# Bias-segment matmuls rebuilt on three stacked bf16 parts, and the group-combination matmuls merged over groups

A Trainium2 kernel in raw Bass, reviewed for correctness before it was run.

## The reference

~~~python
import jax, jax.numpy as jnp
from jax import lax
import numpy as np
D_MODEL = 1024
BATCH = 1
SEQ = 512
DEPTH = 1
HEAD_DIM = 64
A_GROUPS = ((128, 1), (512, 4), (2048, 16))
A_HEADS = 4
B_Q_HEADS = 8
B_KV_HEADS = 2
B_GROUP = B_Q_HEADS // B_KV_HEADS
B_WINDOW = 128
C_HEADS = 4
X_HEADS = 4
MEM_LEN = 256
D_FF = -(-8 * D_MODEL // (3 * 256)) * 256
NUM_BUCKETS = 32
MAX_DISTANCE = 2048
BLOCK = 128
N_A_BIAS = len(A_GROUPS) * A_HEADS
N_BIAS_HEADS = N_A_BIAS + B_Q_HEADS
FGATE_BIAS = 3.0
NEG_INF = -1e30
LN_EPS = 1e-5
ALPHA = (2 * DEPTH) ** 0.25
BETA = (8 * DEPTH) ** -0.25
IN_SPLITS = (
    len(A_GROUPS) * A_HEADS * HEAD_DIM,
    len(A_GROUPS) * A_HEADS * HEAD_DIM,
    len(A_GROUPS) * A_HEADS * HEAD_DIM,
    B_Q_HEADS * HEAD_DIM,
    B_KV_HEADS * HEAD_DIM,
    B_KV_HEADS * HEAD_DIM,
    C_HEADS * HEAD_DIM,
    C_HEADS * HEAD_DIM,
    C_HEADS * HEAD_DIM,
    C_HEADS,
    3 * D_MODEL,
)
IN_WIDTH = sum(IN_SPLITS)
SPLIT_POINTS = [int(p) for p in np.cumsum(IN_SPLITS)[:-1]]
kernel_name = "hybrid_dilated_swa_fox_deepnorm"
def layer_norm(x, g, b):
    xf = x.astype(jnp.float32)
    mu = jnp.mean(xf, axis=-1, keepdims=True)
    var = jnp.mean(jnp.square(xf - mu), axis=-1, keepdims=True)
    return ((xf - mu) * lax.rsqrt(var + LN_EPS) * g + b).astype(x.dtype)
def t5_bucket(dist):
    max_exact = NUM_BUCKETS // 2
    safe = np.maximum(dist, max_exact).astype(np.float32)
    large = max_exact + (np.log(safe / max_exact) / np.log(MAX_DISTANCE / max_exact)
                         * (NUM_BUCKETS - max_exact)).astype(np.int32)
    large = np.minimum(large, NUM_BUCKETS - 1)
    return np.where(dist < max_exact, dist, large).astype(np.int32)
def band_geometry(n_blocks, window, dilation):
    i = np.arange(BLOCK)[:, None]
    j = np.arange(2 * BLOCK)[None, :]
    delta = i + BLOCK - j
    band = (delta >= 0) & (delta <= window)
    k_abs = np.arange(n_blocks)[:, None, None] * BLOCK + j[None] - BLOCK
    mask = band[None] & (k_abs >= 0)
    buckets = t5_bucket(np.maximum(delta, 0) * dilation)
    return mask, buckets
def banded_attention(q, k, v, bias, mask, sinks=None):
    N, L, Hkv, G, dh = q.shape
    nb = mask.shape[0]
    pad = nb * BLOCK - L
    q = jnp.pad(q, ((0, 0), (0, pad), (0, 0), (0, 0), (0, 0)))
    k = jnp.pad(k, ((0, 0), (BLOCK, pad), (0, 0), (0, 0)))
    v = jnp.pad(v, ((0, 0), (BLOCK, pad), (0, 0), (0, 0)))
    qb = q.reshape(N, nb, BLOCK, Hkv, G, dh)
    kb = k.reshape(N, nb + 1, BLOCK, Hkv, dh)
    vb = v.reshape(N, nb + 1, BLOCK, Hkv, dh)
    kw = jnp.concatenate([kb[:, :-1], kb[:, 1:]], axis=2)
    vw = jnp.concatenate([vb[:, :-1], vb[:, 1:]], axis=2)
    s = jnp.einsum('nbqhgd,nbkhd->nbhgqk', qb, kw).astype(jnp.float32) + bias
    s = jnp.where(mask[None, :, None, None], s, NEG_INF)
    m = jnp.max(s, axis=-1, keepdims=True)
    if sinks is not None:
        sink = sinks.astype(jnp.float32)[None, None, :, :, None, None]
        m = jnp.maximum(m, sink)
    p = jnp.exp(s - m)
    denom = jnp.sum(p, axis=-1, keepdims=True)
    if sinks is not None:
        denom = denom + jnp.exp(sink - m)
    o = jnp.einsum('nbhgqk,nbkhd->nbqhgd', (p / denom).astype(v.dtype), vw)
    lse = (m + jnp.log(denom))[..., 0]
    o = o.reshape(N, nb * BLOCK, Hkv, G, dh)[:, :L]
    lse = lse.transpose(0, 1, 4, 2, 3).reshape(N, nb * BLOCK, Hkv, G)[:, :L]
    return o, lse
def dilated_attention(qa, ka, va, rel_bias):
    Bsz, S = qa.shape[:2]
    outs, lses = [], []
    for g, (window, dil) in enumerate(A_GROUPS):
        L = S // dil
        nb = -(-L // BLOCK)
        mask, buckets = band_geometry(nb, window // dil, dil)
        bias = rel_bias[buckets][..., g * A_HEADS:(g + 1) * A_HEADS].astype(jnp.float32)
        bias = bias.transpose(2, 0, 1)[:, None]
        def strided(t):
            return t.reshape(Bsz, L, dil, A_HEADS, HEAD_DIM).transpose(0, 2, 1, 3, 4).reshape(
                Bsz * dil, L, A_HEADS, HEAD_DIM)
        o, lse = banded_attention(strided(qa[:, :, g])[:, :, :, None], strided(ka[:, :, g]),
                                  strided(va[:, :, g]), bias, mask)
        o = o[:, :, :, 0].reshape(Bsz, dil, L, A_HEADS, HEAD_DIM).transpose(0, 2, 1, 3, 4)
        lse = lse[..., 0].reshape(Bsz, dil, L, A_HEADS).transpose(0, 2, 1, 3)
        outs.append(o.reshape(Bsz, S, A_HEADS, HEAD_DIM))
        lses.append(lse.reshape(Bsz, S, A_HEADS))
    o = jnp.stack(outs, axis=0)
    wts = jax.nn.softmax(jnp.stack(lses, axis=0), axis=0)
    o = jnp.einsum('gbsh,gbshd->bshd', wts.astype(o.dtype), o)
    return o.reshape(Bsz, S, A_HEADS * HEAD_DIM)
def window_gqa_with_sinks(qb, kb, vb, sinks, rel_bias):
    Bsz, S = qb.shape[:2]
    mask, buckets = band_geometry(S // BLOCK, B_WINDOW - 1, 1)
    bias = rel_bias[buckets][..., N_A_BIAS:N_BIAS_HEADS].astype(jnp.float32)
    bias = bias.transpose(2, 0, 1).reshape(B_KV_HEADS, B_GROUP, BLOCK, 2 * BLOCK)
    o, _ = banded_attention(qb, kb, vb, bias, mask, sinks)
    return o.reshape(Bsz, S, B_Q_HEADS * HEAD_DIM)
def forgetting_attention(qc, kc, vc, fgate_logit):
    Bsz, S, H, dh = qc.shape
    nb = S // BLOCK
    c = jnp.cumsum(jax.nn.log_sigmoid(fgate_logit.astype(jnp.float32)), axis=1)
    qblk = qc.reshape(Bsz, nb, BLOCK, H, dh).transpose(1, 0, 2, 3, 4)
    cblk = c.reshape(Bsz, nb, BLOCK, H).transpose(1, 0, 2, 3)
    c_k = c.transpose(0, 2, 1)
    kpos = jnp.arange(S)
    def one_block(args):
        q_i, c_i, blk = args
        s = jnp.einsum('bqhd,bkhd->bhqk', q_i, kc).astype(jnp.float32)
        s = s + c_i.transpose(0, 2, 1)[..., None] - c_k[:, :, None, :]
        qpos = blk * BLOCK + jnp.arange(BLOCK)
        s = jnp.where(kpos[None, :] <= qpos[:, None], s, NEG_INF)
        p = jax.nn.softmax(s, axis=-1)
        return jnp.einsum('bhqk,bkhd->bqhd', p.astype(vc.dtype), vc)
    o = lax.map(one_block, (qblk, cblk, jnp.arange(nb)))
    return o.transpose(1, 0, 2, 3, 4).reshape(Bsz, S, H * dh)
def hybrid_mixer(x, w_in, b_in, sinks, w_a, w_b, w_c, w_out, rel_bias):
    Bsz, S, _ = x.shape
    proj = x @ w_in + b_in
    qa, ka, va, qb, kb, vb, qc, kc, vc, fc, gates = jnp.split(proj, SPLIT_POINTS, axis=-1)
    scale = HEAD_DIM ** -0.5
    na = len(A_GROUPS)
    o_a = dilated_attention((qa * scale).reshape(Bsz, S, na, A_HEADS, HEAD_DIM),
                            ka.reshape(Bsz, S, na, A_HEADS, HEAD_DIM),
                            va.reshape(Bsz, S, na, A_HEADS, HEAD_DIM), rel_bias)
    o_b = window_gqa_with_sinks((qb * scale).reshape(Bsz, S, B_KV_HEADS, B_GROUP, HEAD_DIM),
                                kb.reshape(Bsz, S, B_KV_HEADS, HEAD_DIM),
                                vb.reshape(Bsz, S, B_KV_HEADS, HEAD_DIM),
                                sinks.reshape(B_KV_HEADS, B_GROUP), rel_bias)
    o_c = forgetting_attention((qc * scale).reshape(Bsz, S, C_HEADS, HEAD_DIM),
                               kc.reshape(Bsz, S, C_HEADS, HEAD_DIM),
                               vc.reshape(Bsz, S, C_HEADS, HEAD_DIM), fc)
    g = jax.nn.sigmoid(gates.astype(jnp.float32)).astype(x.dtype).reshape(Bsz, S, 3, D_MODEL)
    merged = g[:, :, 0] * (o_a @ w_a) + g[:, :, 1] * (o_b @ w_b) + g[:, :, 2] * (o_c @ w_c)
    return merged @ w_out
def memory_cross_attention(x, mem, w_q, w_kv, w_o):
    Bsz, S, _ = x.shape
    M = mem.shape[1]
    q = (x @ w_q).reshape(Bsz, S, X_HEADS, HEAD_DIM) * (HEAD_DIM ** -0.5)
    k, v = jnp.split(mem @ w_kv, 2, axis=-1)
    k = k.reshape(Bsz, M, X_HEADS, HEAD_DIM)
    v = v.reshape(Bsz, M, X_HEADS, HEAD_DIM)
    p = jax.nn.softmax(jnp.einsum('bshd,bmhd->bhsm', q, k).astype(jnp.float32), axis=-1)
    o = jnp.einsum('bhsm,bmhd->bshd', p.astype(v.dtype), v).reshape(Bsz, S, X_HEADS * HEAD_DIM)
    return o @ w_o
def swiglu(x, w_in, w_out):
    a, b = jnp.split(x @ w_in, 2, axis=-1)
    return (jax.nn.silu(a) * b) @ w_out
def setup_inputs(seed: int = 0) -> dict:
    key = jax.random.key(seed)
    ks = jax.random.split(key, 24)
    def nrm(k, shape, scale):
        return jax.random.normal(k, shape, jnp.float32) * scale
    offs = np.concatenate([[0], np.cumsum(IN_SPLITS)])
    col_scale = np.ones((IN_WIDTH,), np.float32)
    for idx in (2, 5, 8):
        col_scale[offs[idx]:offs[idx + 1]] = BETA
    bias_shift = np.zeros((IN_WIDTH,), np.float32)
    bias_shift[offs[9]:offs[10]] = FGATE_BIAS
    xkv_scale = np.concatenate([np.ones((X_HEADS * HEAD_DIM,), np.float32),
                                np.full((X_HEADS * HEAD_DIM,), BETA, np.float32)])
    wa_in = A_HEADS * HEAD_DIM
    wb_in = B_Q_HEADS * HEAD_DIM
    wc_in = C_HEADS * HEAD_DIM
    wx = X_HEADS * HEAD_DIM
    return {
        "x": nrm(ks[0], (BATCH, SEQ, D_MODEL), 1.0),
        "mem": nrm(ks[1], (BATCH, MEM_LEN, D_MODEL), 1.0),
        "w_in": nrm(ks[2], (DEPTH, D_MODEL, IN_WIDTH), D_MODEL ** -0.5) * jnp.asarray(col_scale),
        "b_in": nrm(ks[3], (DEPTH, IN_WIDTH), 0.02) + jnp.asarray(bias_shift),
        "attn_sinks": nrm(ks[4], (DEPTH, B_Q_HEADS), 0.5),
        "w_branch_a": nrm(ks[5], (DEPTH, wa_in, D_MODEL), wa_in ** -0.5 * BETA),
        "w_branch_b": nrm(ks[6], (DEPTH, wb_in, D_MODEL), wb_in ** -0.5 * BETA),
        "w_branch_c": nrm(ks[7], (DEPTH, wc_in, D_MODEL), wc_in ** -0.5 * BETA),
        "w_mix_out": nrm(ks[8], (DEPTH, D_MODEL, D_MODEL), D_MODEL ** -0.5 * BETA),
        "ln1_g": 1.0 + nrm(ks[9], (DEPTH, D_MODEL), 0.02),
        "ln1_b": nrm(ks[10], (DEPTH, D_MODEL), 0.02),
        "w_xq": nrm(ks[11], (DEPTH, D_MODEL, wx), D_MODEL ** -0.5),
        "w_xkv": nrm(ks[12], (DEPTH, D_MODEL, 2 * wx), D_MODEL ** -0.5) * jnp.asarray(xkv_scale),
        "w_xo": nrm(ks[13], (DEPTH, wx, D_MODEL), wx ** -0.5 * BETA),
        "ln2_g": 1.0 + nrm(ks[14], (DEPTH, D_MODEL), 0.02),
        "ln2_b": nrm(ks[15], (DEPTH, D_MODEL), 0.02),
        "w_ffn_in": nrm(ks[16], (DEPTH, D_MODEL, 2 * D_FF), D_MODEL ** -0.5 * BETA),
        "w_ffn_out": nrm(ks[17], (DEPTH, D_FF, D_MODEL), D_FF ** -0.5 * BETA),
        "ln3_g": 1.0 + nrm(ks[18], (DEPTH, D_MODEL), 0.02),
        "ln3_b": nrm(ks[19], (DEPTH, D_MODEL), 0.02),
        "rel_bias": nrm(ks[20], (NUM_BUCKETS, N_BIAS_HEADS), 0.5),
    }
def reference(x, mem, w_in, b_in, attn_sinks, w_branch_a, w_branch_b, w_branch_c, w_mix_out,
              ln1_g, ln1_b, w_xq, w_xkv, w_xo, ln2_g, ln2_b, w_ffn_in, w_ffn_out,
              ln3_g, ln3_b, rel_bias):
    for l in range(DEPTH):
        h = hybrid_mixer(x, w_in[l], b_in[l], attn_sinks[l], w_branch_a[l], w_branch_b[l],
                         w_branch_c[l], w_mix_out[l], rel_bias)
        x = layer_norm(ALPHA * x + h, ln1_g[l], ln1_b[l])
        h = memory_cross_attention(x, mem, w_xq[l], w_xkv[l], w_xo[l])
        x = layer_norm(ALPHA * x + h, ln2_g[l], ln2_b[l])
        h = swiglu(x, w_ffn_in[l], w_ffn_out[l])
        x = layer_norm(ALPHA * x + h, ln3_g[l], ln3_b[l])
    return x
_drawn_inputs = setup_inputs
def setup_inputs(seed=0):
    import zlib
    import numpy as np
    out = dict(_drawn_inputs(seed))
    spreads = {}
    factors = {'attn_sinks': 30.181,
     'w_branch_a': 3.544,
     'w_branch_b': 3.098,
     'ln1_g': 7.702,
     'ln1_b': 7.868,
     'ln2_g': 7.864,
     'ln2_b': 7.782,
     'ln3_g': 8.474,
     'ln3_b': 8.274,
     'rel_bias': 6.383}
    for name, (base, spread) in spreads.items():
        noise = np.random.default_rng([zlib.crc32(name.encode()), seed]).standard_normal(out[name].shape)
        drawn = base * np.exp(spread * noise) if base else spread * noise
        out[name] = __import__('jax').numpy.asarray(drawn.astype(out[name].dtype))
    for name, factor in factors.items():
        out[name] = (out[name] * factor).astype(out[name].dtype)
    return out
~~~

## The kernel before

This version passed the check below.

Parts that the change does not touch are left out, as marked.

~~~python
from contextlib import ExitStack
import numpy as np
import concourse.bass as bass
from concourse import mybir
from concourse.alu_op_type import AluOpType as ALU
F32 = mybir.dt.float32
F32R = mybir.dt.float32r
BF16 = mybir.dt.bfloat16
ACT = mybir.ActivationFunctionType
P = 128
D = 1024
SEQ = 512
MEM = 256
DH = 64
KT = D // P
TT = SEQ // P
N_AH, N_G = 4, 3
N_BH, N_BKV, N_CH, N_XH = 8, 2, 4, 4
D_FF = 2816
N_BIAS = N_G * N_AH + N_BH
N_BUCKETS, MAX_DIST = 32, 2048
ALPHA = 2.0 ** 0.25
LN_EPS = 1e-5
SCALE = DH ** -0.5
MASK = -1e30
HUGE = 3e38
# ... lines 27 to 29 left out
GATES = 3844
IN_W = GATES + 3 * D
VBC_N = 128 + 256 + 4
SEG1, SEG4, SEG16 = 3 * P - 1, 2 * P - 1, 2 * P - 1
SEG_N = SEG1 + SEG4 + SEG16
PT_SLOTS = 4
TAB_A_AFTER, TAB_B_AFTER = 7, 9
SEG_CUT = 448
ROW_COPIES = 16
LINE_PAD = 112
PAD_LINE = 488
HOLD_SMALL = 320
N_TAB_A = 3 * (P // ROW_COPIES)
N_TAB_ALL = N_TAB_A + P // ROW_COPIES
# ... lines 44 to 60 left out
T_QA, T_KA, T_KC, T_QB, T_N = 0, 6, 12, 16, 22
T_KB, T_QC, T_MASK, T_RECIP, T_WIDE = T_KA, T_KA + 2, T_KC + 2, T_QA + 2, T_QA + 4
OUT_TILES = [0, 1, T_QB, T_QB + 1, T_QB + 2, T_QB + 3, T_QC, T_QC + 1]
N_OUT_AB = 5
PV0 = 0
PV12 = 2
PQA = 6
PVBC = 18
PQB = 22
PG = 31
PM = 63
PKX = 71
PXQ = 73
PVX = 75
PXO = 77
PF = 79
PO = PF + 2 * (D_FF // P)
P_END = PO + D_FF // P
N_PAIR = D // 256
FF_T = D_FF // P
FF_PAIR = FF_T // 2
FRONT = ([("piece", 18), ("scores", 0), ("piece", 19), ("scores", 1), ("piece", 20), ("scores", 2), ("piece", 21),
          ("scores", 3), ("piece", 22), ("piece", 23), ("piece", 24), ("forward", 0), ("piece", 25), ("piece", 26),
          ("piece", 27), ("back", 0), ("piece", 28), ("piece", 29), ("turns", 0), ("piece", 30)])
AMID_SCORES = 24
GATE_AHEAD = 2
MIX_ORDER = [2, 3, 0, 1]
X_TURNS = [(0, 0), (1, 0), (0, 1), (1, 1), (2, 0), (2, 1), (3, 0), (3, 1)]
X_BANK = (2, 3, 4, 5, 6, 7, 2, 3)
BY_HALVES = (TT, TT + 1)
N_TAIL = 6
def band_at(t):
    return 0 if t == 0 else P + (t - 1) * 256
N_SELF = 12
N_GROUP_PAIRS = 22
C_AT = [0, 128, 384, 768]
C_SCORES_AT = [10, 12, 14, 16]
# ... lines 98 to 171 left out
def build_layer(nc, A, out):
    JOBS = make_jobs() + make_cross_jobs()
    SIDE = side_work(JOBS)
    N_JOB = len(JOBS)
# ... lines 176 to 206 left out
    N_ACC = len(acc_end)
    N_XACC = N_XH
    FIRST_X = N_ACC - N_XACC
    N_OUT = FIRST_X // 2
# ... lines 211 to 224 left out
    rows1 = nc.dram_tensor("rows1", (N_AH + N_BH, ROW_COPIES, SEG1), F32, kind="Internal")
    rows4 = nc.dram_tensor("rows4", (N_AH, ROW_COPIES, SEG4), F32, kind="Internal")
    rows16 = nc.dram_tensor("rows16", (N_AH, ROW_COPIES, SEG16), F32, kind="Internal")
    with ExitStack() as ctx:
        def sem(name):
            return ctx.enter_context(nc.semaphore(name))
        def sb(name, shape, dt=F32, stack=None):
            return (stack or ctx).enter_context(nc.sbuf_tensor(name, shape, dt))
# ... lines 233 to 284 left out
            sb("pad_vbc", [P, LINE_PAD], F32, st)
            tab1 = sb("tab1", [P, N_AH + N_BH, 256], F32, st)
            tab4 = sb("tab4", [P, N_AH, P], F32, st)
            tab16 = sb("tab16", [P, N_AH, P], F32, st)
            prob = sb("prob", [P, 4, 2048], F32, st)
            pt = sb("pt", [P, PT_SLOTS, 512], F32, st)
        causal = qk[:, T_MASK, :]
        with ExitStack() as st:
            sb("hold_qk", [P, T_N * SEQ + TT * 768 + TT * VBC_N + LINE_PAD], F32, st)
            mem_nat = sb("mem_nat", [P, 2, D], F32, st)
            sb("hold_tab", [P, (N_AH + N_BH) * 256 - 2 * D + 2 * N_AH * P], F32, st)
            x_nat = sb("x_nat", [P, TT, D], F32, st)
            one_hot = sb("one_hot", [N_BUCKETS, SEG_N], F32, st)
            seg_mask = sb("seg_mask", [N_BIAS, SEG_N], F32, st)
            seg_row = sb("seg_row", [N_BIAS, SEG_N], F32, st)
            b_rows = sb("b_rows", [54, P], F32, st)
            rel = sb("rel", [N_BUCKETS, N_BIAS], F32, st)
            sb("hold_p", [P, 4 * 2048 - TT * D - 3 * SEG_N - P - N_BIAS], F32, st)
            bv = sb("bv", [P, 768 + VBC_N], F32, st)
            parts = sb("parts", [P, 3, TT * N_G * 2 * N_AH], BF16, st)
            rest = sb("rest", [P, TT * N_G * 2 * N_AH], F32, st)
            moved = sb("moved", [P, TT * 2 * 24], F32, st)
            shift = sb("shift", [P, 896], BF16, st)
        PAD_V = TT * (768 + VBC_N) - KT * SEQ + LINE_PAD
        with ExitStack() as keep:
            resid = sb("resid", [P, TT, D], F32, keep)
            gb = sb("gb", [P, 2, D], F32, keep)
            squares = sb("squares", [P, D], BF16, keep)
            with ExitStack() as st:
                sg = sb("sg", [P, 6, 512], F32, st)
# ... lines 315 to 340 left out
                ox_hi = sb("ox_hi", [P, 2, SEQ], F32R, st)
                ox_lo = sb("ox_lo", [P, 2, SEQ], F32R, st)
            with ExitStack() as st:
                h_hi = sb("h_hi", [P, FF_T, SEQ], F32R, st)
                h_lo = sb("h_lo", [P, FF_T, SEQ], F32R, st)
        ps = ctx.enter_context(nc.psum_tensor("ps", [P, 8, 512], F32))
        raw_in = [sem(f"raw_in{i}") for i in range(2)]
        first_in = sem("first_in")
        first_hi, first_lo = sem("first_hi"), sem("first_lo")
        hi_done, lo_done, piece_done = sem("hi_done"), sem("lo_done"), sem("piece_done")
        x_in = {turn: sem(f"x_in{turn[0]}_{turn[1]}") for turn in X_TURNS}
        mem_in, small_in, resid_in = sem("mem_in"), sem("small_in"), sem("resid_in")
        const_ready = sem("const_ready")
        turned, turn_hi, turn_lo = sem("turned"), sem("turn_hi"), sem("turn_lo")
        mem_turned, mem_hi, mem_lo = sem("mem_turned"), sem("mem_hi"), sem("mem_lo")
        seg_ps, seg_ready, seg_out, table_in = sem("seg_ps"), sem("seg_ready"), sem("seg_out"), sem("table_in")
        proj_out = sem("proj_out")
        score_ps = sem("score_ps")
        neg_ready, exp_done, rsum_ready = sem("neg_ready"), sem("exp_done"), sem("rsum_ready")
        prob_dve, prob_pool = sem("prob_dve"), sem("prob_pool")
        esink_done = sem("esink_done")
        pt_ps, pt_act, pt_dve, av_done = sem("pt_ps"), sem("pt_act"), sem("pt_dve"), sem("av_done")
        acc_act, acc_dve = sem("acc_act"), sem("acc_dve")
        recip_wide, recip_ps, recip_out = sem("recip_wide"), sem("recip_ps"), sem("recip_out")
        dve_step = sem("dve_step")
        pool_step = sem("pool_step")
        parts_ready, moved_ps, diff_ready, comb_exp = sem("parts_ready"), sem("moved_ps"), sem("diff_ready"), sem("comb_exp")
        fparts_ready, back_ps, factor_ready = sem("fparts_ready"), sem("back_ps"), sem("factor_ready")
# ... lines 369 to 386 left out
        POOL_SCALES = (1, 3)
# ... lines 388 to 403 left out
        RECIP_AT = [n + 1 for n in out_begin[N_AH:]]
        SUMS_AT = {j: 2 * j - 4 if j < 8 else C_SCORES_AT[j - 7] + 1 for j in [4, 5, 6, 7, 8, 10]}
# ... lines 406 to 410 left out
        X_RECIP = (2, 7)
# ... lines 412 to 518 left out
        CG, CM, CF, CO = 16, 32, 40, 40 + 2 * FF_PAIR
# ... lines 520 to 525 left out
        G_ARR = [32, 64]
        block = ctx.enter_context(nc.Block())
        @block.sync
        def _(sp):
            first_chunk = raw[0][:, :].rearrange("p (k c) -> p k c", k=KT)
            for n, (t, hf) in enumerate(X_TURNS):
                if t < 2:
                    cols = slice(512 * hf, 512 * hf + 512)
                    sp.dma_start(x_nat[:, t, cols], A["x"][0, t * P:(t + 1) * P, cols]).then_inc(x_in[t, hf], 16)
                elif hf == 0:
                    sp.dma_start(x_nat[:, t, :], A["x"][0, t * P:(t + 1) * P, :]).then_inc(x_in[t, hf], 16)
                if n == 0:
                    sp.dma_start(first_chunk[:, 0:4, :], chunk_loads(0)[0][1][:, 0:4, :]).then_inc(first_in, 16)
            sp.dma_start(first_chunk[:, 4:8, :], chunk_loads(0)[0][1][:, 4:8, :]).then_inc(raw_in[0], 16)
            def load(c):
                if c >= 2:
                    sp.wait_ge(lo_done, last_piece(c - 2) + 1)
                for dst, src in chunk_loads(c):
                    sp.dma_start(dst, src).then_inc(raw_in[c % 2], 16)
            load(1)
            for dst, src in ((b_rows[0:30, :], A["b_in"][0:1, 0:30 * P].rearrange("a (n p) -> (a n) p", p=P)),
                             (b_rows[30:54, :], A["b_in"][0:1, GATES:IN_W].rearrange("a (n p) -> (a n) p", p=P)),
                             (rel[:, :], A["rel_bias"]), (one_hot[:, :], A["one_hot"]), (seg_mask[:, :], A["seg_mask"]),
                             (bv[:, 0:768], A["b_in"][0:1, VA0:VA0 + 768].to_broadcast([P, 768])),
                             (bv[:, 768:896], A["b_in"][0:1, VB0:VB0 + 128].to_broadcast([P, 128])),
                             (bv[:, 896:1156], A["b_in"][0:1, VC0:VC0 + 260].to_broadcast([P, 260])),
                             (sink[:, :], A["attn_sinks"][0:1, :].to_broadcast([P, N_BH]))):
                sp.dma_start(dst, src).then_inc(small_in, 16)
            def tables(tab, rows, h0, nh, width, cols):
                for a in range(0, P, ROW_COPIES):
                    src = bass.AP(rows, h0 * ROW_COPIES * width + P - 1 - a,
                                  [[width - 1, ROW_COPIES], [ROW_COPIES * width, nh], [1, cols]])
                    sp.dma_start(tab[a:a + ROW_COPIES, h0:h0 + nh, :], src).then_inc(table_in, 16)
            for c in range(2, CG):
                load(c)
# ... lines 561 to 580 left out
            for c in range(CM, CF):
                load(c)
                if c == CM:
                    sp.wait_ge(o_ab_lo, N_OUT_AB)
                    sp.wait_ge(o_lo_done, KT - N_OUT_AB)
                    sp.dma_start(resid[:, :, :], A["x"][0].rearrange("(t p) n -> p t n", p=P)).then_inc(resid_in, 16)
                    for i, w in enumerate(("ln1_g", "ln1_b")):
                        sp.dma_start(gb[:, i, :], A[w][0:1, :].to_broadcast([P, D])).then_inc(gb_in, 16)
            sp.wait_ge(norm_done, TT)
            for i, w in enumerate(("ln2_g", "ln2_b")):
                sp.dma_start(gb[:, i, :], A[w][0:1, :].to_broadcast([P, D])).then_inc(gb_in, 16)
            for i in range(FF_PAIR):
# ... lines 593 to 597 left out
            sp.wait_ge(norm_done, 2 * TT)
            for i, w in enumerate(("ln3_g", "ln3_b")):
                sp.dma_start(gb[:, i, :], A[w][0:1, :].to_broadcast([P, D])).then_inc(gb_in, 16)
            for n in range(FF_PAIR):
# ... lines 602 to 613 left out
        def _(pool):
            pool.memset(ident[:, :], 0.0).then_inc(pool_step, 1)
            pool.wait_ge(pool_step, 1)
            pool.affine_select(out=ident[:, :], in_=ident[:, :], compare_op=ALU.not_equal, fill=1.0, base=0,
                               pattern=[[-1, P]], channel_multiplier=1).then_inc(const_ready, 1)
            steps = 1
            for m, v in ((shift, 0.0), (spread, 0.0), (upper, 1.0), (half, -0.5), (gates_t, 0.0), (causal, 0.0),
                         (pick[:, :, :].rearrange("p a b -> p (a b)"), -1.0)):
                pool.memset(m[:, :], v).then_inc(pool_step, 1)
                steps += 1
            pool.wait_ge(pool_step, steps)
            pool.affine_select(out=shift[:, :], in_=shift[:, :], compare_op=ALU.not_equal, fill=1.0, base=384,
                               pattern=[[-1, 896]], channel_multiplier=1).then_inc(const_ready, 1)
            pool.affine_select(out=spread[:, :], in_=spread[:, :], compare_op=ALU.not_equal, fill=1.0, base=3,
                               pattern=[[-1, 516]], channel_multiplier=4).then_inc(const_ready, 1)
            pool.affine_select(out=upper[:, 0:P], in_=upper[:, 0:P], compare_op=ALU.is_ge, fill=0.0, base=0,
                               pattern=[[1, P]], channel_multiplier=-1).then_inc(const_ready, 1)
            pool.affine_select(out=causal[:, SEQ - P:], in_=causal[:, SEQ - P:], compare_op=ALU.is_ge, fill=MASK, base=0,
                               pattern=[[-1, P]], channel_multiplier=1).then_inc(const_ready, 1)
            pool.affine_select(out=pick[:, :, :], in_=pick[:, :, :], compare_op=ALU.is_ge, fill=0.0, base=0,
                               pattern=[[-67, 2], [-6, 2]], channel_multiplier=1).then_inc(pool_step, 1)
            steps += 1
            pool.wait_ge(pool_step, steps)
            pool.affine_select(out=pick[:, :, :], in_=pick[:, :, :], compare_op=ALU.is_ge, fill=0.0, base=2,
                               pattern=[[67, 2], [6, 2]], channel_multiplier=-1).then_inc(const_ready, 1)
            pool.wait_ge(seg_ready, 3)
            copies = ((rows1, 0, 0, N_AH, 0, SEG1), (rows1, N_AH, N_G * N_AH, N_BH, 0, SEG1),
                      (rows4, 0, N_AH, N_AH, SEG1, SEG4), (rows16, 0, 2 * N_AH, N_AH, SEG1 + SEG4, SEG16))
            for rows, to, h0, nh, at, width in copies:
                pool.dma_start(rows.ap()[to:to + nh, :, :],
                               seg_row[h0:h0 + nh, at:at + width].unsqueeze(1).broadcast_to([nh, ROW_COPIES, width])).then_inc(seg_out, 16)
            def scale_probs(j):
                for v, f in scale_units(j):
                    pool.tensor_scalar(v, v, f, None, ALU.mult).then_inc(prob_pool, 1)
            pool.wait_ge(factor_ready, 2)
            for j in POOL_SCALES:
                scale_probs(j)
            def widen(k):
# ... lines 652 to 665 left out
            for m in range(N_OUT_AB):
# ... lines 667 to 672 left out
                pool.tensor_tensor(o_lo[:, m, :], qk[:, OUT_TILES[m], :], o_hi[:, m, :].bitcast(F32),
                                   ALU.subtract).then_inc(o_ab_lo, 1)
            def widen_cross(pair):
                c = stat_col("X", 2 * pair, 0)
# ... lines 677 to 690 left out
        def _(act):
            def split(p):
# ... lines 693 to 696 left out
                src, hi, _ = raw_piece(p)
                act.copy(hi, src).then_inc(hi_done, 1)
            def turn_drain(n, count):
                t, hf = n // 2, n % 2
# ... lines 701 to 703 left out
            def first_split(q):
                act.wait_ge(first_in, 16)
                cols = slice(512 * q, 512 * q + 512)
                act.copy(w_hi[0][:, cols], raw[0][:, cols]).then_inc((first_hi, hi_done)[q], 1)
            def x_drain(n):
                t, hf = X_TURNS[n]
# ... lines 710 to 728 left out
            def pt_drain(n):
                if pt_count(n)[0] is pt_act:
# ... lines 731 to 734 left out
                    w = P * len(JOBS[j][1][g][0])
                    act.copy(turned_probs(n)[:, 0:w], ps[:, turn_bank(n), 0:w]).then_inc(pt_act, 1)
            def first_part(k):
                act.wait_ge(av_done, acc_end[2 * k] + 1)
                half_ = acc_half("A0", k)
                act.copy(qk[half_, k // 2, :], ps[half_, acc_bank(2 * k), :]).then_inc(acc_act, 1)
            def recip_copy(k):
                act.wait_ge(recip_ps, k - N_AH + 1)
                act.wait_ge(acc_dve, k - 1)
                act.copy(qk[:, T_RECIP + k % 2, :], ps[:, recip_bank(k), :]).then_inc(recip_out, 1)
            def cross_recip(pair):
                act.wait_ge(recip_ps, N_OUT - N_AH + pair + 1)
                if pair:
                    act.wait_ge(xm_done, 2)
                act.copy(xr[:, :], ps[:, X_RECIP[pair], :]).then_inc(recip_out, 1)
            def cross_hi(u):
                cols = slice(256 * (u % 2), 256 * (u % 2) + 256)
                act.wait_ge(xm_done, u + 1)
                act.copy(ox_hi[:, u // 2, cols], xm[:, cols]).then_inc(ox_hi_done, 1)
            act.wait_ge(const_ready, 1)
            act.copy(esink[:, 0:1], ident[:, 0:1])
            for n in range(2 * TT):
                x_drain(n)
                if n == 0:
                    first_split(0)
                    first_split(1)
                if n == 6:
                    split(1)
            for p in range(0, 18):
                if p >= 1:
                    split(p + 1)
                if p == PQA + 3:
                    for n in range(4):
                        act.wait_ge(mem_turned, n + 1)
                        m, hf = n // 2, n % 2
                        act.copy(memt_hi[:, 4 * hf:4 * hf + 4, m * P:(m + 1) * P],
                                 ps[:, 2 + n, :].rearrange("p (k c) -> p k c", k=4)).then_inc(mem_hi, 1)
            for what, n in front_for_splitters():
                if what == "split":
                    if n != AMID_SCORES:
                        split(n)
                elif what == "scores":
                    for b in range(len(JOBS[n][0])):
                        exps(n, b)
# ... lines 779 to 791 left out
            def out_hi(m):
                act.copy(o_hi[:, m, :], qk[:, OUT_TILES[m], :]).then_inc(o_hi_done, 1)
            for i in range(N_GROUP_PAIRS):
                if i + 1 < N_GROUP_PAIRS:
# ... lines 796 to 823 left out
            def gate_split(i, q, wrap):
# ... lines 825 to 831 left out
                v = raw[slot][:, :].rearrange("p (k c) -> p k c", k=KT)[:, :, (q % 2) * P:(q % 2 + 1) * P]
                act.copy(w_hi[p % 2][:, :].rearrange("p (k c) -> p k c", k=KT), v).then_inc(hi_done, 1)
            gate_iteration(0, False, first=True)
            with act.Fori(1, N_PAIR - 1) as i:
# ... lines 836 to 891 left out
            F_BASE = [arrive_at[CF - 2], arrive_at[CF - 1]]
            def ffn_split(i, q, wrap):
# ... lines 894 to 897 left out
                v = raw[slot][:, :].rearrange("p (k c) -> p k c", k=KT)[:, :, (q % 2) * P:(q % 2 + 1) * P]
                act.copy(w_hi[p % 2][:, :].rearrange("p (k c) -> p k c", k=KT), v).then_inc(hi_done, 1)
            def ffn_iteration(i, first=False, last=False):
                for q in range(4):
# ... lines 902 to 919 left out
        def _(dve):
# ... lines 921 to 927 left out
            def rest_of(p):
                dve.wait_ge(hi_done, p + 1)
                src, hi, lo = raw_piece(p)
                dve.tensor_tensor(lo, src, f32(hi), ALU.subtract).then_inc(lo_done, 1)
            def turn_drain(n, count):
                t, hf = n // 2, n % 2
                dve.wait_ge(turn_hi, count + 1)
                at = (slice(None), slice(4 * hf, 4 * hf + 4), slice(t * P, (t + 1) * P))
                dve.tensor_tensor(xt_lo[at], ps[:, 2 * t + hf, :].rearrange("p (k c) -> p k c", k=4),
                                  f32(xt_hi[at]), ALU.subtract).then_inc(turn_lo, 1)
            def first_rest(q):
                dve.wait_ge((first_hi, hi_done)[q], 1)
                cols = slice(512 * q, 512 * q + 512)
                dve.tensor_tensor(w_lo[0][:, cols], raw[0][:, cols], f32(w_hi[0][:, cols]),
                                  ALU.subtract).then_inc((first_lo, lo_done)[q], 1)
            def x_drain(n):
                t, hf = X_TURNS[n]
                dve.wait_ge(turn_hi, n + 1)
                at = (slice(None), slice(4 * hf, 4 * hf + 4), slice(t * P, (t + 1) * P))
                dve.tensor_tensor(xt_lo[at], ps[:, X_BANK[n], :].rearrange("p (k c) -> p k c", k=4),
                                  f32(xt_hi[at]), ALU.subtract).then_inc(turn_lo, 1)
            def split3(dst, src, tmp):
                link(dve.tensor_copy(dst[:, 0, :], src))
# ... lines 951 to 1060 left out
            def cross_lo(u):
                cols = slice(256 * (u % 2), 256 * (u % 2) + 256)
                dve.wait_ge(ox_hi_done, u + 1)
                dve.tensor_tensor(ox_lo[:, u // 2, cols], xm[:, cols], f32(ox_hi[:, u // 2, cols]), ALU.subtract).then_inc(oxl_done, 1)
            def out_drain(k):
                kind, h, _ = acc_kind[2 * k]
# ... lines 1067 to 1085 left out
            def small_tables():
                dve.wait_ge(seg_ps, 3)
                dve.tensor_copy(bias_t[:, :], ps[:, 6, 448:502]).then_inc(seg_ready, 1)
                dve.tensor_tensor(seg_row[:, 0:SEG_CUT], ps[0:N_BIAS, 7, 0:SEG_CUT], seg_mask[:, 0:SEG_CUT], ALU.add).then_inc(seg_ready, 1)
                dve.tensor_tensor(seg_row[:, SEG_CUT:SEG_N], ps[0:N_BIAS, 6, 0:SEG_N - SEG_CUT], seg_mask[:, SEG_CUT:SEG_N],
                                  ALU.add).then_inc(seg_ready, 1)
                link(dve.tensor_scalar(neg_sink[:, :], sink[:, :], -1.0, None, ALU.mult))
                dve.wait_ge(seg_ready, 1)
            for p in range(0, 18):
                if p >= 1:
                    rest_of(p + 1)
                if p == PV0 + 1:
                    dve.wait_ge(small_in, 16 * 9)
                drain_piece(p)
                if p == PV12 - 1:
                    small_tables()
                if p == PQA + 3:
                    for n in range(4):
                        m, hf = n // 2, n % 2
                        dve.wait_ge(mem_hi, n + 1)
                        at = (slice(None), slice(4 * hf, 4 * hf + 4), slice(m * P, (m + 1) * P))
                        dve.tensor_tensor(memt_lo[at], ps[:, 2 + n, :].rearrange("p (k c) -> p k c", k=4),
                                          f32(memt_hi[at]), ALU.subtract).then_inc(mem_lo, 1)
            dve.wait_ge(table_in, 16 * N_TAB_A)
            for what, n in front_for_splitters():
# ... lines 1111 to 1116 left out
                elif what == "piece":
# ... lines 1118 to 1121 left out
                    if n == 23:
                        dve.wait_ge(act_f, 2)
                        dve.scalar_tensor_tensor(out=logf[:, :, :], in0=vbc[:, :, 384:388], scalar=0.0, in1=fl[:, 2, :, :],
                                                 op0=ALU.min, op1=ALU.subtract).then_inc(dve_step, 1)
                        chain[0] += 1
                        dve.wait_ge(dve_step, chain[0])
# ... lines 1128 to 1132 left out
                elif what == "forward":
# ... lines 1134 to 1136 left out
                    link(dve.tensor_tensor(cum[:, :, :], cum[:, :, :], cum3[:, :, 2, :], ALU.add))
                    left = fl[:, 0, :, :]
                    link(dve.tensor_copy(cparts[:, :, :, 0], cum[:, :, :]))
                    link(dve.tensor_tensor(left, cum[:, :, :], cparts[:, :, :, 0], ALU.subtract))
                    link(dve.tensor_copy(cparts[:, :, :, 1], left))
                    link(dve.tensor_tensor(left, left, cparts[:, :, :, 1], ALU.subtract))
                    dve.tensor_copy(cparts[:, :, :, 2], left).then_inc(cum_ready, 1)
                    dve.wait_ge(moved_ps, 1)
                    link(dve.tensor_copy(moved[:, :], ps[:, 0, 0:192]))
# ... lines 1146 to 1153 left out
                    dve.tensor_tensor(comb_e[:, :, :, :], comb_min[:, :, :].unsqueeze(2).broadcast_to([P, TT, N_G, N_AH]),
                                      stat_nat[:, :, :, 0, :], ALU.subtract).then_inc(diff_ready, 1)
                    dve.wait_ge(comb_exp, 1)
                    link(dve.tensor_tensor(comb_z[:, :, :, :], comb_e[:, :, :, :], stat_nat[:, :, :, 1, :], ALU.mult))
# ... lines 1158 to 1176 left out
            def out_lo(m):
                dve.wait_ge(o_hi_done, m - N_OUT_AB + 1)
                dve.tensor_tensor(o_lo[:, m, :], qk[:, OUT_TILES[m], :], f32(o_hi[:, m, :]), ALU.subtract).then_inc(o_lo_done, 1)
            dve.wait_ge(table_in, 16 * N_TAB_ALL)
            for i in range(N_GROUP_PAIRS):
# ... lines 1182 to 1197 left out
            def gate_rest(i, q, wrap):
# ... lines 1199 to 1203 left out
                dve.tensor_tensor(w_lo[s][:, :].rearrange("p (k c) -> p k c", k=KT), v,
                                  f32(w_hi[s][:, :]).rearrange("p (k c) -> p k c", k=KT), ALU.subtract).then_inc(lo_done, 1)
            MERGE_STEPS = 6
            def gate_iteration(i, last):
                for q in range(8):
                    if 0 < q < 7:
                        gate_rest(i, q + 1, 0)
                    if q >= 6:
# ... lines 1212 to 1236 left out
                        dve.wait_ge(merge_step, step(5))
                        dve.tensor_tensor(ml, mt[:, 0, :], f32(mh), ALU.subtract).then_inc(merge_step, 1)
            gate_iteration(0, False)
            with dve.Fori(1, N_PAIR - 1) as i:
# ... lines 1241 to 1379 left out
            def ffn_rest(i, q, wrap):
# ... lines 1381 to 1384 left out
                dve.tensor_tensor(w_lo[s][:, :].rearrange("p (k c) -> p k c", k=KT), v,
                                  f32(w_hi[s][:, :]).rearrange("p (k c) -> p k c", k=KT), ALU.subtract).then_inc(lo_done, 1)
            def ffn_iteration(i, first=False, last=False):
                for q in range(4):
# ... lines 1389 to 1392 left out
                    if q >= 2:
# ... lines 1394 to 1405 left out
                        dve.wait_ge(ffn_step, i * 4 + (2 * b + 2))
                        dve.tensor_tensor(hl, ht[:, :], f32(hh), ALU.subtract).then_inc(h_done, 1)
            ffn_iteration(0, first=True)
            with dve.Fori(1, FF_PAIR - 1) as i:
# ... lines 1410 to 1421 left out
        def _(pe):
            def mm3(dst, a_hi, a_lo, b_hi, b_lo, start, stop):
                pe.matmul(dst, a_hi, b_hi, start=start, stop=False)
                pe.matmul(dst, a_lo, b_hi, start=False, stop=False)
                return pe.matmul(dst, a_hi, b_lo, start=False, stop=stop)
            def tile_piece(p, bank, a_hi=xt_hi, a_lo=xt_lo, cols=slice(0, SEQ), at=0, signal=True, ks=range(KT)):
                wh, wl = (w.rearrange("p (k c) -> p k c", k=KT) for w in split_slot(p))
                n = cols.stop - cols.start
# ... lines 1430 to 1468 left out
            def first_products(x, w, q):
                for k in (2 * q, 2 * q + 1):
                    pe.matmul(ps[:, 0, 0:256], x[:, k, 0:P], w[0][:, 256 * k:256 * k + 256], start=x is xt_hi and w is w_hi and k == 0,
                              stop=False, skip_group_check=True)
            def keep_warm(n):
                for _ in range(n):
                    pe.matmul(ps[:, 7, 0:P], ident[:, :], ident[:, :], start=True, stop=True)
            keep_warm(4)
            turn_x(0)
# ... lines 1478 to 1490 left out
            turn_x(3)
            turn_x(4)
            values(0, 1)
            turn_x(5)
            turn_x(6)
            values(0, 2)
            turn_x(7)
            values(0, 3).then_inc(piece_done, 1)
            pe.wait_ge(lo_done, 2)
            for t in range(TT):
                ins = values(1, t)
            ins.then_inc(piece_done, 1)
            pe.wait_ge(small_in, 16 * 9)
            pe.transpose(ps[:, 6, 448:502], b_rows[:, :], ident[0:54, 0:54]).then_inc(seg_ps, 1)
            pe.matmul(ps[0:N_BIAS, 7, 0:SEG_CUT], rel[:, :], one_hot[:, 0:SEG_CUT], start=True, stop=True).then_inc(seg_ps, 1)
            pe.matmul(ps[0:N_BIAS, 6, 0:SEG_N - SEG_CUT], rel[:, :], one_hot[:, SEG_CUT:SEG_N], start=True,
                      stop=True).then_inc(seg_ps, 1)
            for p in range(PV12, PQA):
                pe.wait_ge(lo_done, p + 1)
                v_piece(p, 2 * (p - PV12), 2, 512, lambda t: (2 + t, 0, 0, 0), residue)
            for p in range(PQA, PVBC):
                n = p - PQA
                pe.wait_ge(lo_done, p + 1)
                if n == 0:
                    pe.wait_ge(seg_ready, 3)
                elif n == 2:
                    pe.wait_ge(proj_out, 2)
                elif n >= 4:
# ... lines 1519 to 1526 left out
            def operands(kind, h, t):
                rows = slice(t * P, (t + 1) * P)
                band = slice(max(t - 1, 0) * P, (t + 1) * P)
                half_ = slice(64 * (h % 2), 64 * (h % 2) + 64)
                if kind == "X":
                    return qx[half_, h // 2, rows], kx[half_, h // 2, :]
                if kind == "A0":
                    return qk[half_, T_QA + h // 2, rows], qk[half_, T_KA + h // 2, band]
                if kind in ("A1", "A2"):
                    g = int(kind[1])
                    return qk[half_, T_QA + 2 * g + h // 2, rows], qk[half_, T_KA + 2 * g + h // 2, rows]
                if kind == "B":
                    return qk[half_, T_QB + h // 2, rows], qk[half_, T_KB + h // 4, band]
                return qk[half_, T_QC + h // 2, rows], qk[half_, T_KC + h // 2, 0:(t + 1) * P]
            def key_gates(h, n):
                half_ = slice(64 * (h % 2), 64 * (h % 2) + 64)
# ... lines 1543 to 1603 left out
            def times_v(n):
                work = []
                for i in (n, n + 1):
# ... lines 1607 to 1614 left out
                    work.append([(ps[acc_half(kind, h), acc_bank(m), q0:q0 + cols], v_tile(kind, h, kb),
                                  turned_probs(i)[:, c0:c0 + cols], first and x == 0, last and x == len(products) - 1)
                                 for x, (kb, c0, cols, q0) in enumerate(products)])
                a, b = work
                for x in range(max(len(a), len(b))):
                    for one in (a, b):
                        y = x - max(len(a), len(b)) + len(one)
                        if y >= 0:
                            dst, lhs, rhs, start, stop = one[y]
                            ins = pe.matmul(dst, lhs, rhs, start=start, stop=stop, skip_group_check=True)
                            if y == len(one) - 1:
                                ins.then_inc(av_done, 1)
            for what, n in FRONT:
# ... lines 1628 to 1640 left out
                        pe.wait_ge(proj_out, 18 + m + 1)
                        tile_piece(p, 4 + (m + 3) % 4)
                elif what == "turns":
                    pe.wait_ge(proj_out, 22 + 7)
                    turn_probs(n)
                    turn_probs(n + 1)
                elif what == "forward":
                    pe.wait_ge(neg_ready, units_before[4])
                    pe.wait_ge(parts_ready, 1)
                    pe.wait_ge(const_ready, 5)
                    pv = parts[:, :, :].rearrange("p c (t g x) -> p c t g x", t=TT, g=N_G)
                    for t in range(TT):
                        for g in range(2):
                            at = (t * 2 + g) * 24
                            for s in range(TT):
                                c = P * t - s + 3
                                ins = pe.matmul(ps[:, 0, at:at + 24], spread[:, c:c + P], pv[:, :, s, g + 1, :],
                                                start=(s == 0), stop=(s == TT - 1))
                    ins.then_inc(moved_ps, 1)
                    pe.wait_ge(lparts_ready, 1)
                    lv = lparts[:, :, :].rearrange("p c (t h) -> p c t h", t=TT)
                    for t in range(TT):
                        for s in range(t + 1):
                            m = upper[:, 0:P] if s == t else upper[:, P:2 * P]
                            ins = pe.matmul(ps[:, 1, 12 * t:12 * t + 12], m, lv[:, :, s, :], start=(s == 0), stop=(s == t))
                    ins.then_inc(cum_ps, 1)
                else:
                    pe.wait_ge(cum_ready, 1)
                    for at in (0, 64):
                        for t in range(TT):
                            ins = pe.matmul(ps[at:at + 3 * N_CH, 3, t * P:(t + 1) * P],
                                            cparts[:, t, :, :].rearrange("p h c -> p (h c)"), shift[:, 384:384 + P], start=True,
                                            stop=True)
                    ins.then_inc(cumt_ps, 1)
                    pe.wait_ge(fparts_ready, 1)
                    fv = parts[:, :, 0:48].rearrange("p c (t g h) -> p c t g h", t=TT, g=N_G)
                    for g in range(2):
                        for s in range(TT):
                            at = (g * TT + s) * 12
                            for t in range(TT):
                                c = 384 + s - P * t
                                ins = pe.matmul(ps[:, 2, at:at + 12], shift[:, c:c + 4 * (P - 1) + 1:4], fv[:, :, t, g + 1, :],
                                                start=(t == 0), stop=(t == TT - 1))
                    ins.then_inc(back_ps, 1)
            pe.wait_ge(factor_ready, 2)
            pe.wait_ge(cumt_out, 2)
            pe.wait_ge(const_ready, 6)
            for i in range(N_GROUP_PAIRS):
                if 2 * i + 2 == group_index[(N_SELF - 2, 0)]:
                    pe.wait_ge(lo_done, PG + 1)
                    pe.wait_ge(neg_ready, bank_units_end[(N_SELF - 1, 0)])
                    tile_piece(PG, 0, signal=False, ks=range(GATE_AHEAD))
                if i + 1 < N_GROUP_PAIRS:
                    turn_probs(2 * i + 2)
                    turn_probs(2 * i + 3)
# ... lines 1696 to 1932 left out
_INS = ["x", "mem", "w_in", "b_in", "attn_sinks", "w_branch_a", "w_branch_b", "w_branch_c", "w_mix_out", "ln1_g", "ln1_b",
        "w_xq", "w_xkv", "w_xo", "ln2_g", "ln2_b", "w_ffn_in", "w_ffn_out", "ln3_g", "ln3_b", "rel_bias"]
def kernel(**inputs):
# ... lines 1936 to 1940 left out
    aps = {name[3:]: nc.dram_tensor(name, a.shape, mybir.dt.from_np(a.dtype), kind="ExternalInput").ap()
           for name, a in arrays.items()}
    out = nc.dram_tensor("out", (1, SEQ, D), F32, kind="ExternalOutput").ap()
# ... lines 1944 to 1947 left out
~~~

## The change

The small table matmuls ran in fp32. The change splits `rel_bias` into three bf16 parts, stacks them on 96 partitions against three copies of the one-hot matrix, and gets the same sum from one bf16 pass per bank. The stationary operand is padded with zeros to 128 columns. The forward and backward combination matmuls now take both dilated groups in one instruction through a permuted access pattern, which halves their number and keeps the PSUM layout.

~~~diff
--- before.py
+++ after.py
@@ -293,14 +293,18 @@
             sb("hold_qk", [P, T_N * SEQ + TT * 768 + TT * VBC_N + LINE_PAD], F32, st)
             mem_nat = sb("mem_nat", [P, 2, D], F32, st)
             sb("hold_tab", [P, (N_AH + N_BH) * 256 - 2 * D + 2 * N_AH * P], F32, st)
             x_nat = sb("x_nat", [P, TT, D], F32, st)
-            one_hot = sb("one_hot", [N_BUCKETS, SEG_N], F32, st)
+            one_hot = sb("one_hot", [3 * N_BUCKETS, SEG_N], F32, st)
             seg_mask = sb("seg_mask", [N_BIAS, SEG_N], F32, st)
             seg_row = sb("seg_row", [N_BIAS, SEG_N], F32, st)
             b_rows = sb("b_rows", [54, P], F32, st)
-            rel = sb("rel", [N_BUCKETS, N_BIAS], F32, st)
-            sb("hold_p", [P, 4 * 2048 - TT * D - 3 * SEG_N - P - N_BIAS], F32, st)
+            rel = sb("rel", [3 * N_BUCKETS, N_BIAS], F32, st)
+            one_hot_b = sb("one_hot_b", [3 * N_BUCKETS, SEG_N + 1], BF16, st)
+            rel_left = sb("rel_left", [3 * N_BUCKETS, 2, N_BIAS], F32, st)
+            rel_part = sb("rel_part", [3 * N_BUCKETS, 2, N_BIAS], BF16, st)
+            rel3 = sb("rel3", [3 * N_BUCKETS, P], BF16, st)
+            sb("hold_p", [P, 4 * 2048 - TT * D - 3 * SEG_N - P - N_BIAS - (SEG_N + 1) // 2 - 3 * N_BIAS - P // 2], F32, st)
             bv = sb("bv", [P, 768 + VBC_N], F32, st)
             parts = sb("parts", [P, 3, TT * N_G * 2 * N_AH], BF16, st)
             rest = sb("rest", [P, TT * N_G * 2 * N_AH], F32, st)
             moved = sb("moved", [P, TT * 2 * 24], F32, st)
@@ -349,8 +353,9 @@
         first_hi, first_lo = sem("first_hi"), sem("first_lo")
         hi_done, lo_done, piece_done = sem("hi_done"), sem("lo_done"), sem("piece_done")
         x_in = {turn: sem(f"x_in{turn[0]}_{turn[1]}") for turn in X_TURNS}
         mem_in, small_in, resid_in = sem("mem_in"), sem("small_in"), sem("resid_in")
+        table_src, one_hot_ready, rel_ready = sem("table_src"), sem("one_hot_ready"), sem("rel_ready")
         const_ready = sem("const_ready")
         turned, turn_hi, turn_lo = sem("turned"), sem("turn_hi"), sem("turn_lo")
         mem_turned, mem_hi, mem_lo = sem("mem_turned"), sem("mem_hi"), sem("mem_lo")
         seg_ps, seg_ready, seg_out, table_in = sem("seg_ps"), sem("seg_ready"), sem("seg_out"), sem("table_in")
@@ -542,11 +547,15 @@
                     sp.wait_ge(lo_done, last_piece(c - 2) + 1)
                 for dst, src in chunk_loads(c):
                     sp.dma_start(dst, src).then_inc(raw_in[c % 2], 16)
             load(1)
+            for i in range(3):
+                rows = slice(N_BUCKETS * i, N_BUCKETS * i + N_BUCKETS)
+                sp.dma_start(one_hot[rows, :], A["one_hot"]).then_inc(table_src, 16)
+                sp.dma_start(rel[rows, :], A["rel_bias"]).then_inc(table_src, 16)
             for dst, src in ((b_rows[0:30, :], A["b_in"][0:1, 0:30 * P].rearrange("a (n p) -> (a n) p", p=P)),
                              (b_rows[30:54, :], A["b_in"][0:1, GATES:IN_W].rearrange("a (n p) -> (a n) p", p=P)),
-                             (rel[:, :], A["rel_bias"]), (one_hot[:, :], A["one_hot"]), (seg_mask[:, :], A["seg_mask"]),
+                             (seg_mask[:, :], A["seg_mask"]),
                              (bv[:, 0:768], A["b_in"][0:1, VA0:VA0 + 768].to_broadcast([P, 768])),
                              (bv[:, 768:896], A["b_in"][0:1, VB0:VB0 + 128].to_broadcast([P, 128])),
                              (bv[:, 896:1156], A["b_in"][0:1, VC0:VC0 + 260].to_broadcast([P, 260])),
                              (sink[:, :], A["attn_sinks"][0:1, :].to_broadcast([P, N_BH]))):
@@ -635,8 +644,20 @@
             steps += 1
             pool.wait_ge(pool_step, steps)
             pool.affine_select(out=pick[:, :, :], in_=pick[:, :, :], compare_op=ALU.is_ge, fill=0.0, base=2,
                                pattern=[[67, 2], [6, 2]], channel_multiplier=-1).then_inc(const_ready, 1)
+            pool.memset(rel3[:, :], 0.0).then_inc(pool_step, 1)
+            pool.wait_ge(table_src, 16 * 6)
+            left = rel[:, :]
+            for i in range(2):
+                pool.tensor_copy(rel_part[:, i, :], left).then_inc(pool_step, 1)
+                pool.wait_ge(pool_step, steps + 2 + 2 * i)
+                pool.tensor_tensor(rel_left[:, i, :], left, rel_part[:, i, :], ALU.subtract).then_inc(pool_step, 1)
+                pool.wait_ge(pool_step, steps + 3 + 2 * i)
+                left = rel_left[:, i, :]
+            for i, left in enumerate((rel[:, :], rel_left[:, 0, :], rel_left[:, 1, :])):
+                rows = slice(N_BUCKETS * i, N_BUCKETS * i + N_BUCKETS)
+                pool.tensor_copy(rel3[rows, 0:N_BIAS], left[rows]).then_inc(rel_ready, 1)
             pool.wait_ge(seg_ready, 3)
             copies = ((rows1, 0, 0, N_AH, 0, SEG1), (rows1, N_AH, N_G * N_AH, N_BH, 0, SEG1),
                       (rows4, 0, N_AH, N_AH, SEG1, SEG4), (rows16, 0, 2 * N_AH, N_AH, SEG1 + SEG4, SEG16))
             for rows, to, h0, nh, at, width in copies:
@@ -762,8 +783,11 @@
                     split(1)
             for p in range(0, 18):
                 if p >= 1:
                     split(p + 1)
+                if p == 1:
+                    act.wait_ge(table_src, 16 * 6)
+                    act.copy(one_hot_b[:, 0:SEG_N], one_hot[:, :]).then_inc(one_hot_ready, 1)
                 if p == PQA + 3:
                     for n in range(4):
                         act.wait_ge(mem_turned, n + 1)
                         m, hf = n // 2, n % 2
@@ -1094,9 +1118,9 @@
             for p in range(0, 18):
                 if p >= 1:
                     rest_of(p + 1)
                 if p == PV0 + 1:
-                    dve.wait_ge(small_in, 16 * 9)
+                    dve.wait_ge(small_in, 16 * 7)
                 drain_piece(p)
                 if p == PV12 - 1:
                     small_tables()
                 if p == PQA + 3:
@@ -1499,12 +1523,14 @@
             pe.wait_ge(lo_done, 2)
             for t in range(TT):
                 ins = values(1, t)
             ins.then_inc(piece_done, 1)
-            pe.wait_ge(small_in, 16 * 9)
+            pe.wait_ge(small_in, 16 * 7)
             pe.transpose(ps[:, 6, 448:502], b_rows[:, :], ident[0:54, 0:54]).then_inc(seg_ps, 1)
-            pe.matmul(ps[0:N_BIAS, 7, 0:SEG_CUT], rel[:, :], one_hot[:, 0:SEG_CUT], start=True, stop=True).then_inc(seg_ps, 1)
-            pe.matmul(ps[0:N_BIAS, 6, 0:SEG_N - SEG_CUT], rel[:, :], one_hot[:, SEG_CUT:SEG_N], start=True,
+            pe.wait_ge(rel_ready, 3)
+            pe.wait_ge(one_hot_ready, 1)
+            pe.matmul(ps[:, 7, 0:SEG_CUT], rel3[:, :], one_hot_b[:, 0:SEG_CUT], start=True, stop=True).then_inc(seg_ps, 1)
+            pe.matmul(ps[:, 6, 0:SEG_N - SEG_CUT], rel3[:, :], one_hot_b[:, SEG_CUT:SEG_N], start=True,
                       stop=True).then_inc(seg_ps, 1)
             for p in range(PV12, PQA):
                 pe.wait_ge(lo_done, p + 1)
                 v_piece(p, 2 * (p - PV12), 2, 512, lambda t: (2 + t, 0, 0, 0), residue)
@@ -1649,14 +1675,12 @@
                     pe.wait_ge(parts_ready, 1)
                     pe.wait_ge(const_ready, 5)
                     pv = parts[:, :, :].rearrange("p c (t g x) -> p c t g x", t=TT, g=N_G)
                     for t in range(TT):
-                        for g in range(2):
-                            at = (t * 2 + g) * 24
-                            for s in range(TT):
-                                c = P * t - s + 3
-                                ins = pe.matmul(ps[:, 0, at:at + 24], spread[:, c:c + P], pv[:, :, s, g + 1, :],
-                                                start=(s == 0), stop=(s == TT - 1))
+                        for s in range(TT):
+                            c = P * t - s + 3
+                            ins = pe.matmul(ps[:, 0, 48 * t:48 * t + 48], spread[:, c:c + P],
+                                            pv[:, :, s, 1:3, :].rearrange("p c g x -> p g c x"), start=(s == 0), stop=(s == TT - 1))
                     ins.then_inc(moved_ps, 1)
                     pe.wait_ge(lparts_ready, 1)
                     lv = lparts[:, :, :].rearrange("p c (t h) -> p c t h", t=TT)
                     for t in range(TT):
@@ -1673,15 +1697,14 @@
                                             stop=True)
                     ins.then_inc(cumt_ps, 1)
                     pe.wait_ge(fparts_ready, 1)
                     fv = parts[:, :, 0:48].rearrange("p c (t g h) -> p c t g h", t=TT, g=N_G)
-                    for g in range(2):
-                        for s in range(TT):
-                            at = (g * TT + s) * 12
-                            for t in range(TT):
-                                c = 384 + s - P * t
-                                ins = pe.matmul(ps[:, 2, at:at + 12], shift[:, c:c + 4 * (P - 1) + 1:4], fv[:, :, t, g + 1, :],
-                                                start=(t == 0), stop=(t == TT - 1))
+                    back = ps[:, 2, 0:96].rearrange("p (g s c h) -> p g s c h", g=2, s=TT, c=3)
+                    for s in range(TT):
+                        for t in range(TT):
+                            c = 384 + s - P * t
+                            ins = pe.matmul(back[:, :, s, :, :], shift[:, c:c + 4 * (P - 1) + 1:4],
+                                            fv[:, :, t, 1:3, :].rearrange("p c g h -> p g c h"), start=(t == 0), stop=(t == TT - 1))
                     ins.then_inc(back_ps, 1)
             pe.wait_ge(factor_ready, 2)
             pe.wait_ge(cumt_out, 2)
             pe.wait_ge(const_ready, 6)
~~~

## The check

The check is the build for the chip, then a run in the instruction-level simulator with its race detector on. The run must end, and the outputs must be finite and agree with the reference within bounds. The ways it can end:

A. it passes
B. a data race: two accesses to the same memory (SBUF, PSUM or DRAM) that nothing orders, a PSUM bank conflict among them
C. a semaphore race: a wait that different increments can meet, or an increment or clear that is not ordered with a wait and can change what the wait sees
D. deadlock or hang: instructions wait on each other for ever, whether the build finds the cycle, the simulator stops, or the run times out
E. NaN or inf turns up in an output or on the way
F. wrong values: finite, but they differ from the reference by more than the check allows
G. a read of memory that was never written or still holds another tile's data, or an access out of bounds
H. the build refuses the kernel: no space, an operand or instruction that the hardware rules do not allow, or a check of the builder such as low-precision accumulation
I. the chip stops the program with an error

## The review, before the run

**SBUF overlay.** The new tensors take 447 + 40 + 20 + 64 = 571 words. `hold_p` shrinks by (893+1)//2 + 60 + 64 = 571, to 698, so the sizes before `bv` still add up to the same. The new tensors sit in the last quarter of `prob`. That quarter already held part of `seg_row`, `b_rows` and `rel`.

The first write of `prob` comes after DVE's `table_in` wait. That wait follows from `seg_out`, `seg_ready` and `seg_ps`, and so from the PE reads of `rel3` and `one_hot_b`. GpSimd's reads are covered through `rel_ready`, and ACT's copy through `one_hot_ready`.

**Input counts.** Six DMAs raise `table_src`, and both waits ask for `16 * 6`. The small list drops from nine entries to seven: two `b_rows`, `seg_mask`, three `bv` and `sink`. Both visible waits become `16 * 7`. All these waits ask for the full total, so no partial completion can satisfy them.

**GpSimd steps.** `steps` is 9 after `pick`.
- The `rel3` memset makes 10 and the first copy 11, matching `steps + 2`.
- The first subtraction makes 12, matching `steps + 3`.
- The second trip reaches 13 and 14, matching its two waits.
- The wait for 11 also covers the memset before the `rel3` row copies.
- `steps` is not advanced afterwards, so a later `pool_step` wait in unseen code would pass early. No visible later line uses it.

**Progress.** PE stops at `rel_ready` 3 and `one_hot_ready` 1. ACT reaches its copy after `split(2)`. That needs chunk 1, which SP issues without a wait, and a split slot that piece 0 releases. PE has already finished piece 1 by then. GpSimd needs only `table_src`, and it has issued every `const_ready` increment before that wait. No cycle appears.

**PSUM banks 6 and 7.** The matmuls now write 128 partitions where they wrote 20. Banks 6 and 7 last held x turns 4 and 5. The value matmuls need both halves of those turns, so their drains come first. The 20 partitions written before already overlapped those reads.

The transpose occupies columns 448 to 502 of bank 6, and the later matmul writes 0 to 445. A starting matmul clears written bits and not data, as the Trainium skill's "PSUM — Partial Sum Buffer" says, so `bias_t` still reads the transpose. Quadrant 0 already met this case before. Reuse waits for `pe.wait_ge(seg_ready, 3)`, after all three DVE reads.

**Numerics.** Rows 0:32, 32:64 and 64:96 of `rel3` hold the rounded value, the rounded first remainder and the rounded second remainder. Three 8-bit significands cover fp32's 24 bits. A one-hot entry is exact in bf16. All 96 rows of both inputs are loaded. The memset fills columns 20:128 of `rel3`, and the unwritten last column of `one_hot_b` is never read.

**Forward matmuls.** The old column was (2t+g)·24 + 8c + x. The new block starts at 48t with order g, c, x, so the column is 48t + 24g + 8c + x, the same. Four blocks make the 192 columns copied to `moved`.

**Backward matmuls.** The old column was (4g+s)·12 + 4c + h. `back` gives 48g + 12s + 4c + h, the same. Its output for one s is two runs of 12.

Each accumulation group closes at the last s or t before the next starts in that bank. A clear therefore cannot damage an open partial sum. The moving operands have three free dimensions, such as strides 8, 96 and 1 in the forward case. They read the same elements of `parts` as before, under the same `parts_ready` and `fparts_ready` waits.

**Operand rules.** The row copies start at partitions 0, 32 and 64 on both sides. `left[rows]` is [32, 20], matching `rel3[rows, 0:N_BIAS]`. Outputs of 448 and 445 fp32 columns each fit one bank. GpSimd touches no PSUM.

The place deserving least trust is the pair of regrouped matmuls, with a three-free-dimension moving operand and, in `back`, a strided PSUM output. Next is any unseen wait on `small_in` or `pool_step`. The layouts come out equal, and nothing visible contradicts the counts.

A 86%, B 3%, C 1%, D 2%, E 1%, F 2%, G 1%, H 4%, I 0%.

Forecast: A

## The result

The version passed the check. It also gave the right result on a Trainium2 chip.

## Which parts matter

Each of these was run through the same check:

- the change without its part at lines 546 to 639 (from `for dst, src in ((b_rows[0:30, :], A["b_in"][0:1, 0:30 * P].rearrange(`) of the kernel before: was refused by the build ("AssertionError: in_.size() = 640, out.size() = 1920 in_.shape = (32, 20), out.shape = (96, 20) /   line 1951, in kernel: build_layer(nc, aps, out) /   line 533, in build_layer: @block.sync")
- the change without its part at lines 1098 to 1506 (from `dve.wait_ge(small_in, 16 * 9)`) of the kernel before: deadlocked ("DeadlockException: Deadlock detected! / simulate(): machine quiescent with 41 timeline(s) still parked — deadlock: /   core 0 I-1398: parked on SemWait { wait: SyncWait { sync_type: semaphore, id: 117, ant_name: Some("small_in"), wait_mode: sem_ge_imm, wait_value: Some(144), wait_reg: None }, receive_overhead_ns: 11 }")
- the change without its part at lines 1653 to 1683 (from `for g in range(2):`) of the kernel before: passed the check

## Why

**Input counts.** In the SP block the short list has seven entries left, each with `.then_inc(small_in, 16)`, so the shown increments reach 112. DVE later asks for `16 * 7` in its piece loop, and PE asks for `16 * 7` after its piece-1 values.

The run without the edits at lines 1098 to 1506 restores `16 * 9` at both waits while SP still issues seven loads. All the shown increments come from that list in the SP block. The simulator parked a wait for 144 on `small_in`. No further increment could arrive. The message does not say which engine I-1398 belongs to. The six loads of `table_src` match the two waits for `16 * 6`.

**Three copies.** `rel` now has 96 rows and A["rel_bias"] has 32. The loop over `rows` on SP loads it three times. Without that part the build refused the load: `in_.size() = 640, out.size() = 1920`. That run stopped in the SP block, so it says nothing about the GpSimd split. The copies matter because each part stays on its own partitions: `pool.tensor_copy(rel3[rows, 0:N_BIAS], left[rows])` has equal rows on both sides. Loading only 32 rows would leave 64 rows of `rel` unwritten before GpSimd reads them (not run).

**GpSimd chain.** `steps` is 9. The memset, copy, subtraction, copy and subtraction bring `pool_step` to 14, and the waits are for 11, 12, 13 and 14. The wait for 11 also orders the memset of `rel3` before its row copies. An offset one lower would let a subtraction start before its copy was known to be done (not run).

**Sum over 96 rows.** The rows hold the rounded value, the rounded first remainder and the rounded second remainder. Three 8-bit significands cover fp32's 24 bits, and one-hot entries are exact in bf16. Stacking `rel` itself three times would have tripled the bias (not run). PE waits for `rel_ready` 3 and `one_hot_ready` 1, which cover both operands.

**Overlay.** 447 + 40 + 20 + 64 = 571 words are added, and `hold_p` shrinks by the same 571. The sizes from `x_nat` to `hold_p` therefore still add up to 8192 words, the size of `prob`. Shrinking `hold_p` by much more would have moved the start of `bv` back into `prob` (not run).

**Regrouped matmuls.** The forward column is 48t + 24g + 8c + x before and after, and the backward column is 48g + 12s + 4c + h before and after. The run without this part also passed, so either form is right and the bf16 tables do not depend on it.

Loop order still matters inside it. The reduction index is innermost, so one group closes before the next `start` in that bank. The Trainium skill's "PSUM — Partial Sum Buffer" says a starting matmul clears the written bits of its whole bank in the quadrants it writes. With t outside s in the backward loop, later groups' starts would clear the bits of earlier open groups, and partial sums would be overwritten (not run).

**Not settled.** No run isolates the GpSimd chain, the ACT copy or the overlay arithmetic. They rest on the counts above and on the full version's pass. None of the runs shows how much time the change saves.

## On a chip

A simulator pass by itself leaves open whether the chip gives the same values under its own timing; the stated result on a Trainium2 chip answers that for what was run there. How many chip runs were made and what the change does to speed rest on nothing shown.

## The review in hindsight

The forecast of a pass was right. What decided it was counting against numbers: "The small list drops from nine entries to seven", with both waits lowered to match, six loads against `16 * 6`, and 571 words added against 571 removed. The run with the old waits deadlocked on 144, which confirms that the `small_in` count was a live hazard and that closing it mattered.

The column formulas were also worked out for both regrouped loops, and the run without that part passed, as equal layouts would predict.

The review gave least trust to "the pair of regrouped matmuls". That part was correct, and the run without it shows only that it is separable, not that the distrust was misplaced. Of the three parts tried, the two that could not be left out were the loads together with the GpSimd split, and the waits together with the new table matmuls. The review had checked the visible wait counts. For the loads it counted the six DMAs and noted that "All 96 rows of both inputs are loaded"; it did not say that the larger `rel` needs the triple load, which the forecast for the whole change did not require.

## What to carry to other kernels

When inputs move from one semaphore to another, recount the old semaphore's increments and recheck every wait on it; a wait left at the old total of 144 against seven loads of 16 deadlocked here. When a tile grows to hold stacked copies, check that each load's source and destination have equal size, since the build refused 32 rows into 96. When matmuls are merged through a permuted access pattern, write the old and new output columns as formulas, and keep each accumulation group closed before the next start in its bank and quadrants.
